# A change to a kernel

A Trainium2 kernel in Tile. Each change is traced through the code before it is run; then its result is given, and at the end why.

## The inputs

From the reference program:

~~~python
D_MODEL = 1024
BATCH = 1
SEQ = 256
DEPTH = 1
D_MIX = D_MODEL
D_A = D_MIX // 2
D_B = D_MIX - D_A
HEAD_CH = 64
N_HEADS_A = D_A // HEAD_CH
N_HEADS_B = D_B // HEAD_CH
CONV_A_WIDTH = 3
CONV_B_WIDTH = 31
D_IN = 3 * D_A + 2 * D_B
N_GROUPS = 4
EXPERTS_PER_GROUP = 8
N_EXPERTS = N_GROUPS * EXPERTS_PER_GROUP
TOP_K_IN_GROUP = 2
D_EXPERT = D_MODEL // 2
EPS = 1e-6
kernel_name = "hybrid_shortconv_conformer_hmoe_encoder"
_drawn_inputs = setup_inputs
def setup_inputs(seed: int = 0) -> dict:
    key = jax.random.key(seed)
    ks = jax.random.split(key, 20)
    f32 = jnp.float32
    nrm = lambda k, shape, scale: jax.random.normal(k, shape, f32) * scale
    L = DEPTH
    return {
        "x": jax.random.normal(ks[0], (BATCH, SEQ, D_MODEL), f32),
        "norm_mix_g": 1.0 + nrm(ks[1], (L, D_MODEL), 0.02),
        "w_in": nrm(ks[2], (L, D_MODEL, D_IN), D_MODEL ** -0.5),
        "conv_a_w": nrm(ks[3], (L, CONV_A_WIDTH, D_A), CONV_A_WIDTH ** -0.5),
        "conv_b_w": nrm(ks[4], (L, CONV_B_WIDTH, D_B), CONV_B_WIDTH ** -0.5),
        "conv_b_bias": nrm(ks[5], (L, D_B), 0.02),
        "ln_b_g": 1.0 + nrm(ks[6], (L, D_B), 0.02),
        "ln_b_b": nrm(ks[7], (L, D_B), 0.02),
        "beta_a": 1.0 + nrm(ks[8], (L, D_A), 0.02),
        "beta_b": 1.0 + nrm(ks[9], (L, D_B), 0.02),
        "w_out": nrm(ks[10], (L, D_MIX, D_MODEL), D_MIX ** -0.5),
        "norm_ffn_g": 1.0 + nrm(ks[11], (L, D_MODEL), 0.02),
        "w_route_group": nrm(ks[12], (L, D_MODEL, N_GROUPS), D_MODEL ** -0.5),
        "b_route_group": nrm(ks[13], (L, N_GROUPS), 0.01),
        "w_route_expert": nrm(ks[14], (L, D_MODEL, N_EXPERTS), D_MODEL ** -0.5),
        "b_route_expert": nrm(ks[15], (L, N_EXPERTS), 0.01),
        "w1": nrm(ks[16], (L, N_EXPERTS, D_MODEL, D_EXPERT), D_MODEL ** -0.5),
        "w3": nrm(ks[17], (L, N_EXPERTS, D_MODEL, D_EXPERT), D_MODEL ** -0.5),
        "w2": nrm(ks[18], (L, N_EXPERTS, D_EXPERT, D_MODEL), D_EXPERT ** -0.5),
        "norm_final_g": 1.0 + nrm(ks[19], (D_MODEL,), 0.02),
    }
def setup_inputs(seed=0):
    import zlib
    import numpy as np
    out = dict(_drawn_inputs(seed))
    spreads = {}
    factors = {'ln_b_g': 3.265,
     'ln_b_b': 3.61,
     'beta_a': 3.465,
     'beta_b': 3.23,
     'norm_ffn_g': 2.863,
     'b_route_group': 8.0,
     'b_route_expert': 4.232,
     'norm_final_g': 2.838}
    for name, (base, spread) in spreads.items():
        noise = np.random.default_rng([zlib.crc32(name.encode()), seed]).standard_normal(out[name].shape)
        drawn = base * np.exp(spread * noise) if base else spread * noise
        out[name] = __import__('jax').numpy.asarray(drawn.astype(out[name].dtype))
    for name, factor in factors.items():
        out[name] = (out[name] * factor).astype(out[name].dtype)
    return out
~~~

## The kernel

This version passes the check below.

~~~python
from contextlib import ExitStack
import concourse.bass as bass
import concourse.tile as tile
from concourse import mybir
from concourse.bass import ds
from concourse.masks import make_identity
from concourse._compat import with_exitstack
FT = mybir.dt.float32
FR = mybir.dt.float32r
BF = mybir.dt.bfloat16
I32 = mybir.dt.int32
U32 = mybir.dt.uint32
AF = mybir.ActivationFunctionType
OP = mybir.AluOpType
AX = mybir.AxisListType
PSUM = bass.MemoryType.PSUM
P = 128
T = 256
D = 1024
KD = D // P
CM = 512
NB = CM // P
E_ALL = 32
GRP = 4
EPG = E_ALL // GRP
F = 512
KF = F // P
CAP = 64
EPS = 1e-6
NEG = -1e30
BIG = 1024.0
RING = 22
WA, WB = 3, 31
HALO = (WB - 1) // 2
@with_exitstack
def encoder_kernel(ctx, tc, x, norm_mix_g, w_in, conv_a_w, conv_b_w, conv_b_bias, ln_b_g, ln_b_b,
                   beta_a, beta_b, w_out, norm_ffn_g, w_route_group, b_route_group,
                   w_route_expert, b_route_expert, w1, w3, w2, norm_final_g, out):
    nc = tc.nc
    PE, V, S, G = nc.tensor, nc.vector, nc.scalar, nc.gpsimd
    ring = ctx.enter_context(tc.tile_pool(name="ring", bufs=1))
    cst = ctx.enter_context(tc.tile_pool(name="cst", bufs=1))
    pacc = ctx.enter_context(tc.tile_pool(name="pacc", bufs=1, space=PSUM))
    ps = ctx.enter_context(tc.tile_pool(name="ps", bufs=2, space=PSUM))
    mixctx = ExitStack()
    mx = mixctx.enter_context(tc.tile_pool(name="mx", bufs=1))
    ctx.enter_context(tc.manual_schedule())
    stream = []
    w_in_v = w_in[0].rearrange("(p k) c -> p k c", k=KD)
    COL = {"i": 0, "b": 1, "c": 2, "v": 3, "g": 4}
    for h in range(2):
        for name in "gv":
            c0 = COL[name] * CM + 256 * h
            stream.append((("in", name, h), w_in_v[:, :, c0:c0 + 256]))
    for name in "cib":
        c0 = COL[name] * CM
        for h in range(2):
            stream.append((("in", name, h), w_in_v[:, 4 * h:4 * h + 4, c0:c0 + CM]))
    w_out_v = w_out[0].rearrange("(b p) d -> p b d", p=P)
    for j in range(4):
        stream.append((("out", j), w_out_v[:, 2 * j:2 * j + 2, :]))
    w1_v = w1[0].rearrange("e (p k) f -> e p k f", k=KD)
    w3_v = w3[0].rearrange("e (p k) f -> e p k f", k=KD)
    w2_v = w2[0].rearrange("e (p k) d -> e p k d", k=KF)
    NP = E_ALL // 2
    W = {"w1": (w1_v, 4), "w3": (w3_v, 4), "w2": (w2_v, 2)}
    seq = [(pr, nm) for pr in range(NP) for nm in ("w1", "w3", "w2") if pr < NP - 2 or nm != "w2"]
    for pr, nm in seq:
        wv, n = W[nm]
        for h in range(1 if (pr, nm) == (NP - 1, "w3") else 2):
            for e in (2 * pr, 2 * pr + 1):
                stream.append(((nm, e, h), wv[e][:, n * h:n * (h + 1), :]))
    for q in range(2):
        for e in (E_ALL - 2, E_ALL - 1):
            stream.append((("w3", e, 1 + q), w3_v[e][:, 4 + 2 * q:6 + 2 * q, :], ("w3", e), q * 1024))
    LAST2 = [(NP - 2, [(0, 256), (256, 256), (512, 256), (768, 256)]),
             (NP - 1, [(0, 256), (256, 256), (512, 256), (768, 128), (896, 128)])]
    COLS = LAST2[1][1]
    for i, c in [(0, 0), (1, 0), (0, 1), (1, 1), (0, 2), (0, 3), (1, 2), (1, 3), (1, 4)]:
        pr, (c0, n) = LAST2[i][0], LAST2[i][1][c]
        for e in (2 * pr, 2 * pr + 1):
            stream.append((("w2", e, c), w2_v[e][:, :, c0:c0 + n], ("w2", e, c0 // 512), c0 % 512 * KF))
    tiles, owner = {}, {}
    free = [(0, n) for n in range(RING)]
    order, shared = [1000], {}
    nxt, keep = [0], [0]
    def slot(key, dt=FT, name="wt"):
        free.sort()
        owner[key] = free.pop(0)[1]
        return ring.tile([P, 2048], dt, name=name, tag=f"w{owner[key]}")
    def done(*keys, rank=None):
        for key in keys:
            order[0] += 1
            free.append((rank or order[0], owner.pop(key)))
    def both(*keys):
        return [(w, key) for key in keys for w in ("hi", "lo")]
    def fill(upto=None, spare=None):
        spare = keep[0] if spare is None else spare
        while nxt[0] < (len(stream) if upto is None else upto):
            key, src, *part = stream[nxt[0]]
            own = part[0] if part else key
            if own not in shared:
                if len(free) <= spare:
                    break
                shared[own] = slot(own)
            o = part[1] if part else 0
            tv = shared[own][:, o:o + src.shape[1] * src.shape[2]].rearrange("p (a b) -> p a b", a=src.shape[1])
            nc.sync.dma_start(out=tv, in_=src)
            tiles[key] = tv
            nxt[0] += 1
    NPR = WB + WA + 5
    R_B, R_A, R_BIAS, R_LG, R_LB, R_BA, R_BB = 0, WB, WB + WA, WB + WA + 1, WB + WA + 2, WB + WA + 3, WB + WA + 4
    vb = mx.tile([P, NB, T], FT, name="vb")
    prow = vb.rearrange("p a b -> p (a b)")[0:NPR, 0:CM]
    s1 = slot("s1")
    ub = s1[:, 0:NB * (T + 2 * HALO)].rearrange("p (b t) -> p b t", b=NB)
    n = NB * (T + 2 * HALO)
    uab = [s1[:, n + i * (T + 2):n + (i + 1) * (T + 2)] for i in range(2)]
    rb = s1[:, 2048 - T:]
    s2 = slot("s2").rearrange("p (n t) -> p n t", t=T)
    g1 = cst.tile([P, KD], FT, name="g1")
    S.dma_start(out=g1, in_=norm_mix_g.rearrange("o (p k) -> (o p) k", k=KD))
    S.dma_start(out=prow[0:WB], in_=conv_b_w[0])
    S.dma_start(out=prow[R_A:R_A + WA], in_=conv_a_w[0])
    S.dma_start(out=prow[R_BA:R_BA + 1], in_=beta_a)
    S.dma_start(out=prow[R_BB:R_BB + 1], in_=beta_b)
    x1 = cst.tile([P, 2, D], FT, name="x1")
    xv = x[0].rearrange("(h p) d -> p h d", p=P)
    nc.sync.dma_start(out=x1[:, 0], in_=xv[:, 0])
    nc.sync.dma_start(out=x1[:, 1], in_=xv[:, 1])
    fill(2)
    for r, a in ((R_BIAS, conv_b_bias), (R_LG, ln_b_g), (R_LB, ln_b_b)):
        nc.sync.dma_start(out=prow[r:r + 1], in_=a)
    fill(4)
    epst = cst.tile([P, 1], FT, name="epst")
    V.memset(epst, EPS)
    warm = cst.tile([P, 1], FT, name="warm")
    S.activation(warm, epst, AF.Sqrt)
    ident = cst.tile([P, P], FT, name="ident")
    make_identity(nc, ident)
    NR = 8 + E_ALL
    g2 = cst.tile([P, KD], FT, name="g2")
    g2r = mx.tile([KD, P], FT, name="g2r")
    wr = cst.tile([P, KD, NR], FT, name="wr")
    brow = cst.tile([1, NR], FT, name="brow")
    V.memset(wr[:, :, GRP:8], 0.0)
    V.memset(brow[:, GRP:8], NEG)
    fill(10)
    nc.sync.dma_start(out=g2, in_=norm_ffn_g.rearrange("o (p k) -> (o p) k", k=KD))
    gf8 = cst.tile([KD, P], FT, name="gf8")
    nc.sync.dma_start(out=gf8, in_=norm_final_g.rearrange("(k p) -> k p", k=KD))
    nc.sync.dma_start(out=g2r, in_=norm_ffn_g.rearrange("o (k p) -> (o k) p", k=KD))
    nc.sync.dma_start(out=wr[:, :, 0:GRP], in_=w_route_group[0].rearrange("(k p) r -> p k r", k=KD))
    nc.sync.dma_start(out=wr[:, :, 8:NR], in_=w_route_expert[0].rearrange("(k p) r -> p k r", k=KD))
    nc.sync.dma_start(out=brow[:, 0:GRP], in_=b_route_group)
    nc.sync.dma_start(out=brow[:, 8:NR], in_=b_route_expert)
    fill(12)
    onesd = cst.tile([P, P], FT, name="onesd")
    V.memset(onesd, 1.0 / CM)
    hsel = cst.tile([P, 2], FT, name="hsel")
    V.memset(hsel, 0.0)
    for a in range(2):
        V.memset(hsel[64 * a:64 * a + 64, a:a + 1], 1.0 / 64.0)
    onerow = cst.tile([1, P], FT, name="onerow")
    V.memset(onerow, 1.0)
    ones_bf = cst.tile([P, P], BF, name="ones_bf")
    V.memset(ones_bf, 1.0)
    tri = cst.tile([P, P], BF, name="tri")
    G.memset(tri, 1.0)
    G.affine_select(out=tri, in_=tri, compare_op=OP.is_gt, fill=0.0, base=0,
                    pattern=[[1, P]], channel_multiplier=-1)
    iota = cst.tile([P, CAP], FT, name="iota")
    G.iota(iota, pattern=[[1, CAP]], base=0, channel_multiplier=0, allow_small_or_imprecise_dtypes=True)
    ioe = cst.tile([P, E_ALL], FT, name="ioe")
    G.iota(ioe, pattern=[[1, E_ALL]], base=0, channel_multiplier=0, allow_small_or_imprecise_dtypes=True)
    gid = cst.tile([P, GRP, EPG], FT, name="gid")
    G.iota(gid, pattern=[[1, GRP], [0, EPG]], base=0, channel_multiplier=0,
           allow_small_or_imprecise_dtypes=True)
    def acc_tiles():
        return [[pacc.tile([P, 512], FT, name=f"acc{a}{b}", tag=f"acc{a}{b}") for b in range(2)]
                for a in range(2)]
    ntmp = [0]
    def tmp():
        ntmp[0] += 1
        return s2[:, ntmp[0] % 8]
    hT = mx.tile([P, KD, T], FT, name="hT")
    ca, y, xT = hT[:, 0:NB], hT[:, NB:], hT
    ss = cst.tile([P, 2], FT, name="ss")
    r1 = cst.tile([P, 2], FT, name="r1")
    pt = [t for row in acc_tiles() for t in row]
    prb = ps.tile([P, T], FT, name="prb", tag="mm")
    for _ in range(14):
        PE.transpose(prb[:, 0:P], ident, ident)
    for h in range(2):
        jk = s1[:, 0:D]
        V.scalar_tensor_tensor(jk, x1[:, h], 1.0, x1[:, h], op0=OP.mult, op1=OP.mult, accum_out=ss[:, h:h + 1])
        xk = x1[:, h].rearrange("p (d k) -> p k d", k=KD)
        for k in range(KD):
            PE.transpose(pt[k // 2][:, (k % 2) * T + h * P:(k % 2) * T + h * P + P], xk[:, k], ident)
    S.activation(r1, ss, AF.Sqrt, bias=epst, scale=1.0 / D)
    V.reciprocal(r1, r1)
    for h in range(2):
        PE.transpose(prb[:, h * P:(h + 1) * P], r1[:, h:h + 1].to_broadcast([P, P]), ident)
    S.copy(rb, prb)
    for k in range(KD):
        V.scalar_tensor_tensor(hT[:, k], pt[k // 2][:, (k % 2) * T:(k % 2) * T + T], g1[:, k:k + 1], rb,
                               op0=OP.mult, op1=OP.mult)
    G.memset(ub[:, :, 0:HALO], 0.0)
    G.memset(ub[:, :, T + HALO:], 0.0)
    for ua in uab:
        G.memset(ua[:, 0:1], 0.0)
        G.memset(ua[:, T + 1:], 0.0)
    xhi = slot("xhi", FR, "xhi").rearrange("p (k t) -> p k t", k=KD)
    xlo = slot("xlo", FR, "xlo").rearrange("p (k t) -> p k t", k=KD)
    hi, lo = {}, {}
    gvh = slot("gvh", FR, "gvh").rearrange("p (n k c) -> p n k c", n=2, k=KD)
    gvl = slot("gvl", FR, "gvl").rearrange("p (n k c) -> p n k c", n=2, k=KD)
    def split_first(n, what):
        w = tiles["in", "gv"[n], 0][:, :, P:2 * P]
        if what == "hi":
            S.copy(gvh[:, n], w)
            hi["gv"[n]] = gvh[:, n]
        else:
            V.tensor_tensor(gvl[:, n], w, gvh[:, n].bitcast(FT), op=OP.subtract)
            lo["gv"[n]] = gvl[:, n]
    def split_hi(key):
        w = tiles[key]
        h_ = slot(("hi", key), FR, "whi").rearrange("p (a b) -> p a b", a=w.shape[1])
        S.copy(h_, w)
        hi[key] = h_
    def split_lo(key, rank, eng=G):
        w = tiles.pop(key)
        l_ = slot(("lo", key), FR, "wlo").rearrange("p (a b) -> p a b", a=w.shape[1])
        eng.tensor_tensor(l_, w, hi[key].bitcast(FT), op=OP.subtract)
        lo[key] = l_
        done(key, rank=rank)
    NPJ = [0]
    def proj(name, b, between=None):
        NPJ[0] += 1
        p = ps.tile([P, T], FT, name="pj", tag=("h", "mm")[NPJ[0] % 2])
        if name in "gv" and b < 2:
            n = [name] * KD
            sl = [(k, slice(0, P)) for k in range(KD)]
        elif name in "gv":
            n = [("in", name, b // 2)] * KD
            sl = [(k, slice(b % 2 * P, (b % 2 + 1) * P)) for k in range(KD)]
        else:
            n = [("in", name, k // 4) for k in range(KD)]
            sl = [(k % 4, slice(b * P, (b + 1) * P)) for k in range(KD)]
        if b == 0 and name in "gv":
            w = tiles["in", name, 0]
            for k in range(KD):
                PE.matmul(p, w[:, k, 0:P], hT[:, k], start=(k == 0), stop=(k == KD - 1))
            return p
        for k in range(KD):
            w = hi[n[k]][:, sl[k][0], sl[k][1]]
            PE.matmul(p, w, xhi[:, k], start=(k == 0), stop=False)
            PE.matmul(p, w, xlo[:, k], start=False, stop=False)
        if between:
            between()
        for k in range(KD):
            PE.matmul(p, lo[n[k]][:, sl[k][0], sl[k][1]], xhi[:, k], start=False, stop=(k == KD - 1))
        return p
    cacc = [pacc.tile([P, 512], FT, name=f"ca{b}", tag=f"acc0{b}") for b in range(2)]
    ready = [False] * NB
    prm = cst.tile([P, NB, NPR], FT, name="prm")
    def conv_one(b):
        a = cacc[b % 2][:, (b // 2) * T:(b // 2) * T + T]
        w = lambda j: prm[:, b, R_B + j:R_B + j + 1]
        V.tensor_scalar(a, ub[:, b, 0:T], w(0), prm[:, b, R_BIAS:R_BIAS + 1], op0=OP.mult, op1=OP.add)
        yield
        for j in range(1, WB):
            V.scalar_tensor_tensor(vb[:, b] if j == WB - 1 else a, ub[:, b, j:j + T], w(j), a,
                                   op0=OP.mult, op1=OP.add)
            yield
    def conv_b():
        run, nxt = [], 0
        while run or nxt < NB:
            while len(run) < 2 and nxt < NB and ready[nxt]:
                run.append(conv_one(nxt))
                nxt += 1
            if not run:
                yield False
                continue
            g = run.pop(0)
            if next(g, "end") != "end":
                run.append(g)
                yield True
    taps = conv_b()
    def run_taps(n):
        for _ in range(n):
            if next(taps, False) is False:
                return
    def sig(p):
        sg = tmp()
        S.activation(sg, p, AF.Sigmoid)
        return sg
    def val(b, sg):
        p = proj("v", b)
        V.tensor_tensor(ub[:, b, HALO:HALO + T], p, sg, op=OP.mult)
        ready[b] = True
    G_, V_, C_, I_, B_ = [[("in", n, h) for h in range(2)] for n in "gvcib"]
    pgt = proj("g", 0)
    split_first(0, "hi")
    for k in (0, 4):
        S.copy(xhi[:, k:k + 4], hT[:, k:k + 4])
        V.tensor_tensor(xlo[:, k:k + 4], hT[:, k:k + 4], xhi[:, k:k + 4].bitcast(FT), op=OP.subtract)
    split_first(0, "lo")
    split_first(1, "hi")
    split_first(1, "lo")
    sg = sig(pgt)
    pp = ps.tile([P, NB, NPR], FT, name="pp", tag="mm")
    for b in range(NB):
        PE.transpose(pp[:, b, :], prow[:, b * P:(b + 1) * P], ident[:NPR, :NPR])
    V.tensor_copy(prm, pp)
    val(0, sg)
    split_hi(G_[1])
    split_lo(G_[1], 23)
    run_taps(13)
    pgt = proj("g", 1)
    split_hi(V_[1])
    sg = sig(pgt)
    split_lo(V_[1], 28)
    val(1, sg)
    done(G_[0], V_[0], rank=17)
    done("gvh", "gvl", rank=22)
    fill(14)
    split_hi(C_[0])
    split_lo(C_[0], 32)
    run_taps(13)
    sg = sig(proj("g", 2))
    val(2, sg)
    split_hi(C_[1])
    split_lo(C_[1], 37)
    split_hi(I_[0])
    run_taps(13)
    sg = sig(proj("g", 3))
    val(3, sg)
    S.activation(warm, epst, AF.Sqrt)
    done(*both(G_[1], V_[1]), rank=35)
    split_lo(I_[0], 41)
    split_hi(I_[1])
    split_lo(I_[1], 46)
    split_hi(B_[0])
    split_lo(B_[0], 50)
    fill(spare=3)
    uas = {}
    def a_in(b):
        ai = tmp()
        S.copy(ai, proj("i", b))
        ua = uab[b % 2]
        G.tensor_tensor(ua[:, 1:T + 1], ai, ca[:, b], op=OP.mult)
        uas[b] = ua
    def a_conv(b):
        ua = uas.pop(b)
        for j in range(WA):
            t = y[:, b] if j == 0 else tmp()
            S.mul(t, ua[:, j:j + T], prm[:, b, R_A + j:R_A + j + 1])
            if j:
                G.tensor_tensor(y[:, b], y[:, b], t, op=OP.add)
    def a_out(b, between=None):
        V.tensor_tensor(y[:, b], proj("b", b, between), y[:, b], op=OP.mult)
    hst, sqh = {}, {}
    def head_stat(g0, b, first):
        if first:
            if b == 0:
                hst[g0] = ps.tile([P, NB, 2, 2], FT, name="hs", tag="mm")
            sqh[b] = tmp()
            S.activation(sqh[b], y[:, g0 + b], AF.Square)
            return
        for n in (b, b + 1):
            for h in range(2):
                PE.matmul(hst[g0][:, n, h], sqh[n][:, h * P:(h + 1) * P], hsel, start=True, stop=True)
    def head_factor(g0, b0, n, copy):
        rs = mx.tile([P, NB, 2, 2], FT, name="rs", bufs=2)
        S.activation(rs[:, 0:n], hst[g0][:, b0:b0 + n], AF.Sqrt, bias=epst)
        V.reciprocal(rs[:, 0:n], rs[:, 0:n])
        out_ = []
        for b in range(n):
            rx = tmp().rearrange("p (h a c) -> p h a c", h=2, a=2)
            copy[b](rx, rs[:, b, :, :, None].to_broadcast([P, 2, 2, 64]))
            out_.append(rx)
        return out_
    def head_bcast(*rxs):
        p = ps.tile([P, 2, T], FT, name="hb", tag="h")
        for i, rx in enumerate(rxs):
            for h in range(2):
                PE.transpose(p[:, i, h * P:(h + 1) * P], rx[:, h].rearrange("p a b -> p (a b)"), ident)
        return [p[:, i] for i in range(len(rxs))]
    for b in (0, 2):
        pc = []
        pc.append(proj("c", b, lambda: pc.append(None)))
        S.copy(ca[:, b], pc[-1])
        S.copy(ca[:, b + 1], proj("c", b + 1))
        if b == 0:
            split_hi(B_[1])
            split_lo(B_[1], 55)
    done(*both(*C_), rank=45)
    fill(spare=2)
    a_in(0)
    split_hi(("out", 2))
    a_in(1)
    split_hi(("out", 3))
    a_conv(0)
    a_in(2)
    a_conv(1)
    a_in(3)
    a_conv(2)
    done(*both(*I_), rank=56)
    fill(spare=2)
    run_taps(94 - 39)
    ascale = {}
    def a_head(b, n):
        for i, r in enumerate(head_factor(0, b, n, [S.copy] * n)):
            ascale[b + i] = r
    def a_scale(b0):
        for b, p in zip((b0, b0 + 1), head_bcast(ascale[b0], ascale[b0 + 1])):
            t = tmp()
            S.mul(t, p, prm[:, b, R_BA:R_BA + 1])
            G.tensor_tensor(y[:, b], y[:, b], t, op=OP.mult)
    acc1 = [pacc.tile([P, 512], FT, name=f"acc1{b}", tag=f"acc1{b}") for b in range(2)]
    accs = [None, acc1]
    def oproj_a(blk, h, nh):
        w = tiles["out", blk // 2][:, blk % 2, nh * 512:(nh + 1) * 512]
        PE.matmul(accs[h][nh], y[:, blk, h * P:(h + 1) * P], w, start=(blk == 0), stop=False)
    a_out(0)
    run_taps(5)
    a_out(1)
    head_stat(0, 0, True)
    a_conv(3)
    run_taps(7)
    head_stat(0, 1, True)
    a_out(2, lambda: head_stat(0, 0, False))
    a_head(0, 2)
    run_taps(8)
    a_out(3, lambda: a_scale(0))
    split_lo(("out", 2), 71)
    done(*both(*B_), "xhi", "xlo", rank=66)
    yhl = slot("yhl", FR, "yhl").rearrange("p (a b t) -> p a b t", a=2, b=NB)
    yhi, ylo = yhl[:, 0], yhl[:, 1]
    head_stat(0, 2, True)
    oproj_a(0, 1, 0)
    oproj_a(0, 1, 1)
    head_stat(0, 3, True)
    run_taps(6)
    head_stat(0, 2, False)
    a_head(2, 2)
    oproj_a(1, 1, 0)
    oproj_a(1, 1, 1)
    a_scale(2)
    split_lo(("out", 3), 78)
    run_taps(200)
    done("s1")
    mu = ps.tile([P, T], FT, name="mu", tag="mm")
    for b in range(NB):
        PE.matmul(mu, onesd, vb[:, b], start=(b == 0), stop=(b == NB - 1))
    fill()
    accs[0] = [pacc.tile([P, 512], FT, name=f"acc0{b}", tag=f"acc0{b}") for b in range(2)]
    rest = [(2, 1, 0), (2, 1, 1), (3, 1, 0), (3, 1, 1)] + [(blk, 0, nh) for blk in range(NB) for nh in range(2)]
    def more(n):
        for _ in range(n):
            if rest:
                oproj_a(*rest.pop(0))
    sqs = ca
    more(1)
    for b in range(NB):
        V.tensor_tensor(vb[:, b], vb[:, b], mu, op=OP.subtract)
        S.activation(sqs[:, b], vb[:, b], AF.Square)
    for b in range(1, NB):
        V.tensor_tensor(sqs[:, 0], sqs[:, 0], sqs[:, b], op=OP.add)
    more(2)
    va = ps.tile([P, 2], FT, name="va", tag="mm")
    for h in range(2):
        PE.matmul(va[:, h:h + 1], sqs[:, 0, h * P:(h + 1) * P], onesd[:, 0:1], start=True, stop=True)
    more(1)
    rv = mx.tile([P, 2], FT, name="rv")
    S.activation(rv, va, AF.Sqrt, bias=epst)
    S.activation(warm, epst, AF.Silu)
    V.reciprocal(rv, rv)
    prv = ps.tile([P, T], FT, name="prv", tag="mm")
    for h in range(2):
        PE.transpose(prv[:, h * P:(h + 1) * P], rv[:, h:h + 1].to_broadcast([P, P]), ident)
    more(2)
    hst[NB] = ps.tile([P, NB, 2, 2], FT, name="hs", tag="mm")
    for b in range(NB):
        V.tensor_tensor(vb[:, b], vb[:, b], prv, op=OP.mult)
        S.activation(vb[:, b], vb[:, b], AF.Silu, bias=prm[:, b, R_LB:R_LB + 1],
                     scale=prm[:, b, R_LG:R_LG + 1])
    S.activation(warm, epst, AF.Sqrt)
    for b in range(NB):
        sq = tmp()
        V.tensor_tensor(sq, vb[:, b], vb[:, b], op=OP.mult)
        for h in range(2):
            PE.matmul(hst[NB][:, b, h], sq[:, h * P:(h + 1) * P], hsel, start=True, stop=True)
    more(1)
    rsb = head_factor(NB, 0, NB, [V.tensor_copy, S.copy, V.tensor_copy, S.copy])
    more(1)
    for b in range(NB):
        if b % 2 == 0:
            hbs = head_bcast(rsb[b], rsb[b + 1])
        p = hbs[b % 2]
        V.scalar_tensor_tensor(vb[:, b], vb[:, b], prm[:, b, R_BB:R_BB + 1], p, op0=OP.mult, op1=OP.mult)
        S.copy(yhi[:, b], vb[:, b])
        V.tensor_tensor(ylo[:, b], vb[:, b], yhi[:, b].bitcast(FT), op=OP.subtract)
    more(8)
    done(("out", 0), ("out", 1), "s2")
    fill()
    def oproj(blk, h, c0, n):
        o = accs[h][c0 // 512][:, c0 % 512:c0 % 512 + n]
        ts_ = slice(h * P, (h + 1) * P)
        cs = slice(c0, c0 + n)
        wh = hi["out", 2 + blk // 2][:, blk % 2, cs]
        wl = lo["out", 2 + blk // 2][:, blk % 2, cs]
        PE.matmul(o, yhi[:, blk, ts_], wh, start=False, stop=False)
        PE.matmul(o, yhi[:, blk, ts_], wl, start=False, stop=False)
        PE.matmul(o, ylo[:, blk, ts_], wh, start=False, stop=(blk == NB - 1 and (c0 + n) % 512 == 0))
    lg = cst.tile([P, 2, NR], FT, name="lg")
    gm = cst.tile([P, 2, 8], FT, name="gm")
    gi = cst.tile([P, 2, 8], U32, name="gi")
    gf = cst.tile([P, 2], FT, name="gf")
    le = cst.tile([P, 2, E_ALL], FT, name="le")
    gidf = gid.rearrange("p a b -> p (a b)")
    em = cst.tile([P, 2, 8], FT, name="em")
    ei = cst.tile([P, 2, 8], U32, name="ei")
    ef = cst.tile([P, 2, 2], FT, name="ef")
    m1 = cst.tile([P, 2, E_ALL], FT, name="m1")
    m2 = cst.tile([P, 2, E_ALL], FT, name="m2")
    mb = cst.tile([P, 2, E_ALL], BF, name="mb")
    pm = cst.tile([P, 2, E_ALL], FT, name="pm")
    def route_a(h):
        V.max(gm[:, h], lg[:, h, 0:8])
        V.max_index(gi[:, h], gm[:, h], lg[:, h, 0:8])
        V.tensor_copy(gf[:, h:h + 1], gi[:, h, 0:1])
        V.tensor_scalar(le[:, h], gidf, gf[:, h:h + 1], NEG, op0=OP.not_equal, op1=OP.mult)
        V.tensor_tensor(le[:, h], le[:, h], lg[:, h, 8:NR], op=OP.add)
        V.max(em[:, h], le[:, h])
        V.max_index(ei[:, h], em[:, h], le[:, h])
    def route_b(h):
        V.tensor_copy(ef[:, h], ei[:, h, 0:2])
        V.tensor_scalar(m1[:, h], ioe, ef[:, h, 0:1], None, op0=OP.is_equal)
        V.scalar_tensor_tensor(mb[:, h], ioe, ef[:, h, 1:2], m1[:, h], op0=OP.is_equal, op1=OP.add)
        V.tensor_scalar(pm[:, h], mb[:, h], -BIG, BIG, op0=OP.mult, op1=OP.add)
    pg = ps.tile([P, KD], FT, name="pg", tag="mm")
    PE.transpose(pg, g2r, ident[:KD, :KD])
    V.tensor_tensor(wr, wr, pg[:, :, None].to_broadcast([P, KD, NR]), op=OP.mult)
    bb = cst.tile([P, NR], FT, name="bb")
    pbb = ps.tile([P, NR], FT, name="pbb", tag="mm")
    PE.matmul(pbb, onerow, brow, start=True, stop=True)
    S.copy(bb, pbb)
    r2 = cst.tile([P, 2], FT, name="r2")
    s4 = cst.tile([P, 2, 4], FT, name="s4")
    def residual(h, q, dve=False):
        sl = slice(q * 256, (q + 1) * 256)
        V.tensor_tensor(x1[:, h, sl], accs[h][q // 2][:, q % 2 * 256:q % 2 * 256 + 256], x1[:, h, sl], op=OP.add)
        if not dve:
            S.activation(vb[:, q], x1[:, h, sl], AF.Square, accum_out=s4[:, h, q:q + 1])
    def square(h, q):
        sl = slice(q * 256, (q + 1) * 256)
        V.scalar_tensor_tensor(vb[:, q], x1[:, h, sl], 1.0, x1[:, h, sl], op0=OP.mult, op1=OP.mult,
                               accum_out=s4[:, h, q:q + 1])
    def turn_x(h, q, copy):
        p = ps.tile([P, 2, P], FT, name="xtp", tag="h")
        for k in range(2):
            PE.transpose(p[:, k], x1[:, h, (2 * q + k) * P:(2 * q + k + 1) * P], ident)
        copy(xT[:, 2 * q:2 * q + 2, h * P:(h + 1) * P], p)
    def logits(h, q):
        hs = slice(h * P, (h + 1) * P)
        if q == 0:
            pls[h] = ps.tile([P, NR], FT, name="pl", tag="mm")
        for k in range(2 * q, 2 * q + 2):
            PE.matmul(pls[h], xT[:, k, hs], wr[:, k], start=(k == 0), stop=(k == KD - 1))
    def scale2(h):
        V.tensor_reduce(out=ss[:, h:h + 1], in_=s4[:, h], axis=AX.X, op=OP.add)
        S.activation(r2[:, h:h + 1], ss[:, h:h + 1], AF.Sqrt, bias=epst, scale=1.0 / D)
        V.reciprocal(r2[:, h:h + 1], r2[:, h:h + 1])
    def finish(h):
        V.scalar_tensor_tensor(lg[:, h], pls[h], r2[:, h:h + 1], bb, op0=OP.mult, op1=OP.add)
    pls = {}
    def onehot_half(g, pr, h, sc):
        for e in range(2):
            n = 2 * pr + e
            V.tensor_scalar(g[:, h, e * CAP:(e + 1) * CAP], iota, pm[:, h, n:n + 1], sc(h, n),
                            op0=OP.is_equal, op1=OP.mult)
    def oproj_b(h, c0, n, between=None):
        for blk in range(NB):
            oproj(blk, h, c0, n)
            if between and blk == 1:
                between()
    def add_b(h, c0, n):
        for q in range(c0 // 256, (c0 + n) // 256):
            residual(h, q)
    pos = ps.tile([P, 2, E_ALL], FT, name="pos", tag="mm")
    def slot_of(h):
        if h:
            PE.matmul(pos[:, 1], ones_bf, mb[:, 0], start=True, stop=False)
            PE.matmul(pos[:, 1], tri, mb[:, 1], start=False, stop=True)
        else:
            PE.matmul(pos[:, 0], tri, mb[:, 0], start=True, stop=True)
        V.tensor_tensor(pm[:, h], pos[:, h], pm[:, h], op=OP.add)
    oproj_b(0, 0, 512)
    add_b(0, 0, 512)
    oproj_b(0, 512, 512)
    add_b(0, 512, 512)
    turn_x(0, 0, S.copy)
    turn_x(0, 1, V.tensor_copy)
    scale2(0)
    oproj_b(1, 0, 512)
    add_b(1, 0, 512)
    turn_x(0, 2, S.copy)
    turn_x(0, 3, S.copy)
    logits(0, 0)
    logits(0, 1)
    def mid():
        logits(0, 2)
        logits(0, 3)
        finish(0)
        route_a(0)
        turn_x(1, 0, S.copy)
        turn_x(1, 1, S.copy)
    oproj_b(1, 512, 512, mid)
    residual(1, 2, True)
    residual(1, 3, True)
    turn_x(1, 2, S.copy)
    square(1, 2)
    turn_x(1, 3, V.tensor_copy)
    S.activation(vb[:, 3], x1[:, 1, 768:], AF.Square, accum_out=s4[:, 1, 3:4])
    scale2(1)
    for q in range(4):
        logits(1, q)
    route_b(0)
    finish(1)
    route_a(1)
    slot_of(0)
    done(*both(("out", 2), ("out", 3)), "yhl")
    gt0 = slot("gt0")[:, 0:4 * CAP].rearrange("p (h s) -> p h s", h=2)
    fill()
    dummy = ps.tile([P, P], FT, name="dummy", tag="h")
    for _ in range(16):
        PE.transpose(dummy, ident, ident)
    route_b(1)
    onehot_half(gt0, 0, 0, lambda h, n: r2[:, h:h + 1])
    slot_of(1)
    onehot_half(gt0, 0, 1, lambda h, n: r2[:, h:h + 1])
    mixctx.close()
    wk = ctx.enter_context(tc.tile_pool(name="wk", bufs=1))
    def onehot(pr, sc):
        g = wk.tile([P, 2, 2 * CAP], FT, name="gt", bufs=2)
        for h in range(2):
            onehot_half(g, pr, h, sc)
        return g
    def gather_half(xg, g, q):
        p = ps.tile([P, 4, P], FT, name="gp", tag="mm")
        for k in range(4):
            for h in range(2):
                xk = x1[:, h].rearrange("p (d k) -> p k d", k=KD)
                PE.matmul(p[:, k], xk[:, 4 * q + k], g[:, h], start=(h == 0), stop=(h == 1))
        V.tensor_tensor(xg[:, 4 * q:4 * q + 4], p,
                        g2[:, 4 * q:4 * q + 4, None].to_broadcast([P, 4, P]), op=OP.mult)
    def xg_tile():
        return wk.tile([P, KD, 2 * CAP], FT, name="xg")
    xgs = {0: xg_tile()}
    for q in range(2):
        gather_half(xgs[0], gt0, q)
    done("gt0")
    w12 = cst.tile([P, 2, 2], FT, name="w12")
    pe_ = cst.tile([P, 2, GRP], FT, name="pe_")
    psel = cst.tile([P, 2], FT, name="psel")
    ngm = cst.tile([P, 2], FT, name="ngm")
    nem = cst.tile([P, 2], FT, name="nem")
    V.tensor_scalar(ngm, gm[:, :, 0], -1.0, None, op0=OP.mult)
    V.tensor_scalar(nem, em[:, :, 0], -1.0, None, op0=OP.mult)
    for h in range(2):
        S.activation(pe_[:, h], lg[:, h, 0:GRP], AF.Exp, bias=ngm[:, h:h + 1], accum_out=psel[:, h:h + 1])
        S.activation(w12[:, h], em[:, h, 0:2], AF.Exp, bias=nem[:, h:h + 1])
    wsum = cst.tile([P, 2], FT, name="wsum")
    V.tensor_tensor(wsum, w12[:, :, 0], w12[:, :, 1], op=OP.add)
    V.tensor_tensor(wsum, wsum, psel, op=OP.mult)
    V.reciprocal(wsum, wsum)
    cw = cst.tile([P, 2, E_ALL], FT, name="cw")
    V.tensor_tensor(w12, w12, wsum[:, :, None].to_broadcast([P, 2, 2]), op=OP.mult)
    V.tensor_tensor(m2, mb, m1, op=OP.subtract)
    V.tensor_tensor(m2, m2, w12[:, :, 1:2].to_broadcast([P, 2, E_ALL]), op=OP.mult)
    V.tensor_tensor(m1, m1, w12[:, :, 0:1].to_broadcast([P, 2, E_ALL]), op=OP.mult)
    V.tensor_tensor(cw, m1, m2, op=OP.add)
    cnt = ps.tile([P, E_ALL], FT, name="cnt", tag="mm")
    PE.matmul(cnt, ones_bf, mb[:, 0], start=True, stop=False)
    PE.matmul(cnt, ones_bf, mb[:, 1], start=False, stop=True)
    cmax = cst.tile([P, 1], FT, name="cmax")
    V.tensor_reduce(out=cmax, in_=cnt, axis=AX.X, op=OP.max)
    cint = cst.tile([P, 1], I32, name="cint")
    V.tensor_copy(cint, cmax)
    accm = acc_tiles()
    def spread(g, gw=None):
        p = ps.tile([P, 2, P], FT, name="gwp", tag="mm")
        for h in range(2):
            PE.transpose(p[:, h], g[:, h], ident)
        gw = wk.tile([P, 2, P], FT, name="gw") if gw is None else gw
        S.copy(gw, p)
        return gw
    acts = {}
    def hidden(pr, nms=("w1", "w3"), meanwhile={}):
        xg = xgs[pr]
        sl = None
        for nm in nms:
            p = ps.tile([P, F], FT, name="ph", tag="h")
            for k in range(KD):
                for e in range(2):
                    if pr == NP - 1 and nm == "w3" and k >= 4:
                        w = tiles[nm, 2 * pr + e, k // 2 - 1][:, k % 2]
                    else:
                        w = tiles[nm, 2 * pr + e, k // 4][:, k % 4]
                    PE.matmul(p[e * CAP:(e + 1) * CAP], xg[:, k, e * CAP:(e + 1) * CAP], w,
                              start=(k == 0), stop=(k == KD - 1))
                if k % 4 == 3 and (nm, 2 * pr, k // 4) in owner:
                    done(*[(nm, 2 * pr + e, k // 4) for e in range(2)])
                    fill()
                if k % 4 == 3 and (nm, k // 4) in meanwhile:
                    meanwhile[nm, k // 4]()
            if nm == "w1":
                acts[pr] = wk.tile([P, F], FT, name="sl", bufs=1)
                S.activation(acts[pr], p, AF.Silu)
        if "w3" in nms:
            V.tensor_tensor(acts[pr], p, acts[pr], op=OP.mult)
        return acts[pr]
    def turn(a, at=None):
        p = ps.tile([P, KF, P], FT, name="tp", tag="mm")
        ak = a.rearrange("p (f k) -> p k f", k=KF)
        for k in range(KF):
            PE.transpose(p[:, k], ak[:, k], ident)
        at = wk.tile([P, KF, P], FT, name="at") if at is None else at
        V.tensor_copy(at, p)
        return at
    def down(pr, at):
        pn = [ps.tile([P, 512], FT, name="yp", tag="mm") for _ in range(2)]
        for kh in range(2):
            for nh in range(2):
                for k in (2 * kh, 2 * kh + 1):
                    for e in range(2):
                        w = tiles["w2", 2 * pr + e, kh]
                        PE.matmul(pn[nh][e * CAP:(e + 1) * CAP], at[:, k, e * CAP:(e + 1) * CAP],
                                  w[:, k % 2, nh * 512:(nh + 1) * 512], start=(k == 0), stop=(k == KF - 1))
            done(*[("w2", 2 * pr + e, kh) for e in range(2)])
            fill()
        ys = []
        for nh in range(2):
            ysb = wk.tile([P, 512], FT, name="ysb", bufs=2)
            S.copy(ysb, pn[nh])
            ys.append(ysb)
        return ys
    def combine(pr, gw, ys):
        for h in range(2):
            for nh in range(2):
                PE.matmul(accm[h][nh], gw[:, h], ys[nh], start=(pr == 0), stop=(pr == NP - 3))
    def general():
        top = nc.values_load(cint[0:1, 0:1], min_val=0, max_val=T)
        with tc.If(top > CAP):
            gen = slot("gen")
            cr, cr2 = [gen[:, i * 2 * E_ALL:(i + 1) * 2 * E_ALL].rearrange("p (h e) -> p h e", h=2) for i in range(2)]
            dg2 = gen[:, 1024:1024 + 2 * P].rearrange("p (h t) -> p h t", h=2)
            V.tensor_scalar(cr, pm, float(CAP), None, op0=OP.is_ge)
            V.tensor_tensor(cr, cr, cw, op=OP.mult)
            tT = slot("tT").rearrange("p (k t) -> p k t", k=KD)
            for h in range(2):
                V.tensor_scalar(dg2[:, h], ident, r2[:, h:h + 1], None, op0=OP.mult)
                xk = x1[:, h].rearrange("p (d k) -> p k d", k=KD)
                for k in range(KD):
                    p = ps.tile([P, P], FT, name="ftp", tag="mm")
                    PE.matmul(p, xk[:, k], dg2[:, h], start=True, stop=True)
                    V.tensor_scalar(tT[:, k, h * P:(h + 1) * P], p, g2[:, k:k + 1], None, op0=OP.mult)
            with tc.For_i(0, E_ALL) as e:
                def fetch(wv, k, n):
                    ts = []
                    for h in range(2):
                        tv = slot((k, n, len(owner))).rearrange("p (a b) -> p a b", b=n)
                        nc.sync.dma_start(out=tv, in_=wv[ds(e, 1)][0][:, h * (k // 2):(h + 1) * (k // 2), :])
                        ts.append(tv)
                    return ts
                f1 = fetch(w1_v, KD, F)
                f3 = fetch(w3_v, KD, F)
                f2 = fetch(w2_v, KF, D)
                for h in range(2):
                    hs = []
                    for f in (f1, f3):
                        p = ps.tile([P, F], FT, name="fh", tag="h")
                        for k in range(KD):
                            PE.matmul(p, tT[:, k, h * P:(h + 1) * P], f[k // 4][:, k % 4],
                                      start=(k == 0), stop=(k == KD - 1))
                        hs.append(p)
                    sl = gen[:, 256:256 + F]
                    S.activation(sl, hs[0], AF.Silu)
                    a = sl
                    V.scalar_tensor_tensor(a, hs[1], cr[:, h, 0:1], sl, op0=OP.mult, op1=OP.mult)
                    at = turn(a, gen[:, 1536:].rearrange("p (k t) -> p k t", k=KF))
                    for nh in range(2):
                        p = ps.tile([P, 512], FT, name="fy", tag="mm")
                        for k in range(KF):
                            PE.matmul(p, at[:, k], f2[k // 2][:, k % 2, nh * 512:(nh + 1) * 512],
                                      start=(k == 0), stop=(k == KF - 1))
                        sl_ = slice(nh * 512, (nh + 1) * 512)
                        V.tensor_tensor(x1[:, h, sl_], p, x1[:, h, sl_], op=OP.add)
                V.tensor_copy(cr2[:, :, 0:E_ALL - 1], cr[:, :, 1:E_ALL])
                V.tensor_copy(cr[:, :, 0:E_ALL - 1], cr2[:, :, 0:E_ALL - 1])
    prev = None
    for pr in range(NP - 1):
        gn = onehot(pr + 1, lambda h, n: r2[:, h:h + 1])
        gs = onehot(pr, lambda h, n: cw[:, h, n:n + 1])
        keep[0] = 2 * int(pr == NP - 3)
        if pr < NP - 2:
            a = hidden(pr, meanwhile={("w1", 1): lambda: combine(*prev)} if prev else {})
            xgs[pr + 1] = xg_tile()
            if prev is None:
                gather_half(xgs[1], gn, 0)
            gw = spread(gs)
            at = turn(a)
            for q in range(0 if prev is not None else 1, 2):
                gather_half(xgs[pr + 1], gn, q)
            prev = (pr, gw, down(pr, at))
        else:
            combine(*prev)
            xl = slot("xl")
            xg = xgs[pr + 1] = slot("xgl")[:, 0:KD * 2 * CAP].rearrange("p (k s) -> p k s", k=KD)
            gfb = xl[:, D:]
            def gains_bcast(nh):
                p = ps.tile([P, 512], FT, name="gfp", tag="mm")
                for k in range(4):
                    PE.matmul(p[:, k * P:(k + 1) * P], ident[0:KD, 4 * nh + k:4 * nh + k + 1].to_broadcast([KD, P]),
                              gf8, start=True, stop=True)
                S.copy(gfb[:, nh * 512:(nh + 1) * 512], p)
            def mid():
                gather_half(xg, gn, 1)
                gsl.append(onehot(pr + 1, lambda h, n: cw[:, h, n:n + 1]))
            gsl = []
            a = hidden(pr, meanwhile={("w1", 1): lambda: gather_half(xg, gn, 0), ("w3", 0): mid})
            gw = spread(gs)
            gwl = spread(gsl[0], xl[:, 0:2 * P].rearrange("p (h t) -> p h t", h=2))
            gains_bcast(0)
            gains_bcast(1)
    ats = []
    hidden(NP - 1, ("w1",), {("w1", 0): lambda: ats.append(turn(a))})
    general()
    S.activation(warm, epst, AF.Sqrt)
    for h in range(2):
        for nh in range(2):
            sl = slice(nh * 512, (nh + 1) * 512)
            V.tensor_tensor(x1[:, h, sl], accm[h][nh], x1[:, h, sl], op=OP.add)
    a = hidden(NP - 1, ("w3",))
    atl = turn(a, xl[:, 2 * P:2 * P + KF * P].rearrange("p (k t) -> p k t", k=KF))
    s6 = cst.tile([P, 2, len(COLS)], FT, name="s6")
    xo = slot("xo").rearrange("p (h d) -> p h d", h=2)
    ysl = slot("ysl").rearrange("p (i n) -> p i n", n=256)
    def down_col(i, c, at):
        pr, cols = LAST2[i]
        n = cols[c][1]
        p = ps.tile([P, n], FT, name="yp", tag="mm")
        for k in range(KF):
            for e in range(2):
                PE.matmul(p[e * CAP:(e + 1) * CAP], at[:, k, e * CAP:(e + 1) * CAP],
                          tiles["w2", 2 * pr + e, c][:, k], start=(k == 0), stop=(k == KF - 1))
        ysb = ysl[:, 2 * (c % 4) + i, 0:n]
        S.copy(ysb, p)
        return ysb
    pls = {}
    def combine_a(c, ysb):
        for h in range(2):
            pool, tag = (pacc, f"acc{h}{c % 2}") if c < 4 else (ps, "h")
            pls[c, h] = pool.tile([P, COLS[c][1]], FT, name="last", tag=tag)
            PE.matmul(pls[c, h], gw[:, h], ysb, start=True, stop=False)
    def combine_b(c, ysb):
        c0, n = COLS[c]
        sl = slice(c0, c0 + n)
        for h in range(2):
            PE.matmul(pls[c, h], gwl[:, h], ysb, start=False, stop=True)
            V.tensor_tensor(x1[:, h, sl], pls[c, h], x1[:, h, sl], op=OP.add)
            if h and c == len(COLS) - 1:
                V.scalar_tensor_tensor(gwl[:, h], x1[:, h, sl], 1.0, x1[:, h, sl], op0=OP.mult, op1=OP.mult,
                                       accum_out=s6[:, h, c:c + 1])
            else:
                S.activation(xo[:, 0, sl], x1[:, h, sl], AF.Square, accum_out=s6[:, h, c:c + 1])
    def gains(c):
        c0, n = COLS[c]
        V.tensor_tensor(xo[:, 1, c0:c0 + n], x1[:, 1, c0:c0 + n], gfb[:, c0:c0 + n], op=OP.mult)
    yb, ya = {}, {}
    for c in range(2):
        ya[c] = down_col(0, c, ats[0])
        if c:
            combine_b(c - 1, yb[c - 1])
        yb[c] = down_col(1, c, atl)
        combine_a(c, ya[c])
    ya[2] = down_col(0, 2, ats[0])
    combine_b(1, yb[1])
    gains(0)
    ya[3] = down_col(0, 3, ats[0])
    combine_a(2, ya[2])
    combine_a(3, ya[3][:, 0:128])
    combine_a(4, ya[3][:, 128:256])
    gains(1)
    yb[2] = down_col(1, 2, atl)
    yb[3] = down_col(1, 3, atl)
    combine_b(2, yb[2])
    yb[4] = down_col(1, 4, atl)
    combine_b(3, yb[3])
    combine_b(4, yb[4])
    gains(2)
    V.tensor_reduce(out=ss, in_=s6, axis=AX.X, op=OP.add)
    S.activation(r2, ss, AF.Sqrt, bias=epst, scale=1.0 / D)
    gains(len(COLS) - 2)
    gains(len(COLS) - 1)
    V.reciprocal(r2, r2)
    ov = out[0].rearrange("(h p) d -> p h d", p=P)
    for c0, n in ((0, 256), (256, 256), (512, 512)):
        sl = slice(c0, c0 + n)
        V.scalar_tensor_tensor(x1[:, 0, sl], x1[:, 0, sl], r2[:, 0:1], gfb[:, sl], op0=OP.mult, op1=OP.mult)
        nc.sync.dma_start(out=ov[:, 0, sl], in_=x1[:, 0, sl])
        S.mul(x1[:, 1, sl], xo[:, 1, sl], r2[:, 1:2])
        nc.sync.dma_start(out=ov[:, 1, sl], in_=x1[:, 1, sl])
_INS = ["x", "norm_mix_g", "w_in", "conv_a_w", "conv_b_w", "conv_b_bias", "ln_b_g", "ln_b_b",
        "beta_a", "beta_b", "w_out", "norm_ffn_g", "w_route_group", "b_route_group",
        "w_route_expert", "b_route_expert", "w1", "w3", "w2", "norm_final_g"]
_OUTS = [((1, 256, 1024), "float32")]
def kernel(**inputs):
    import numpy as _np
    import concourse.bacc as _bacc
    import concourse.tile as _tile
    from concourse.bass_utils import run_bass_kernel_spmd as _run
    nc = _bacc.Bacc("TRN2", target_bir_lowering=False, num_devices=1)
    arrays, args = {}, []
    for name in _INS:
        a = _np.ascontiguousarray(inputs[name])
        arrays[f"in_{name}_dram"] = a
        args.append(nc.dram_tensor(f"in_{name}_dram", a.shape, mybir.dt.from_np(a.dtype), kind="ExternalInput").ap())
    for i, (shape, dtype) in enumerate(_OUTS):
        dt = mybir.dt.from_np(_np.dtype(dtype))
        args.append(nc.dram_tensor(f"out_{i}_dram", shape, dt, kind="ExternalOutput").ap())
    with _tile.TileContext(nc) as tc:
        encoder_kernel(tc, *args)
    r = _run(nc, [arrays], core_ids=[0])
    got = tuple(r.results[0][f"out_{i}_dram"] for i in range(len(_OUTS)))
    return got[0]
~~~

## The check

Each version is built for the chip and then run in the instruction-level simulator with its race detector on. The run must end, and the outputs must be finite and agree with the reference within bounds. A version can fail by a data race, a semaphore race, a deadlock, NaN or inf, wrong values, a read of memory that it has not written, or a refusal by the build. The simulator fills memory that was never written with NaN and refuses most reads of bytes that still belong to an earlier tile. Tile gives a tile its slot at its first write; tiles of one tag take their slots in the order in which the code first writes them, while other ready work may be reordered; a deadlock over slots is found when the kernel is built. The race detector takes semaphore waits and drains, with what follows from them, as order. Queue order serves between TensorE's matmuls and transposes, except in the row-tile case below; on another engine it does not order a compute instruction's write after an earlier compute instruction's read, whatever the distance. It also counts as data races, when nothing orders them, two engines on one PSUM bank and 32-partition quadrant, reads included; two matmuls from different row tiles of one tiling mode into one bank and quadrant; and two Pool instructions in which different Q7 cores both read or both write the same 16 partitions, the cores being counted from each operand's start partition. A wait on an engine's compute instruction covers its earlier compute instructions. Most reads of SBUF or PSUM bytes last written under another tensor's name are refused, padding included.

## Change 1, to the kernel above

~~~diff
--- before.py
+++ after.py
@@ -67,19 +67,23 @@
     seq = [(pr, nm) for pr in range(NP) for nm in ("w1", "w3", "w2") if pr < NP - 2 or nm != "w2"]
     for pr, nm in seq:
         wv, n = W[nm]
-        for h in range(1 if (pr, nm) == (NP - 1, "w3") else 2):
+        for h in range(2 if (pr, nm) != (NP - 1, "w3") else 0):
             for e in (2 * pr, 2 * pr + 1):
                 stream.append(((nm, e, h), wv[e][:, n * h:n * (h + 1), :]))
-    for q in range(2):
-        for e in (E_ALL - 2, E_ALL - 1):
-            stream.append((("w3", e, 1 + q), w3_v[e][:, 4 + 2 * q:6 + 2 * q, :], ("w3", e), q * 1024))
     LAST2 = [(NP - 2, [(0, 256), (256, 256), (512, 256), (768, 256)]),
              (NP - 1, [(0, 256), (256, 256), (512, 256), (768, 128), (896, 128)])]
     COLS = LAST2[1][1]
-    for i, c in [(0, 0), (1, 0), (0, 1), (1, 1), (0, 2), (0, 3), (1, 2), (1, 3), (1, 4)]:
-        pr, (c0, n) = LAST2[i][0], LAST2[i][1][c]
-        for e in (2 * pr, 2 * pr + 1):
-            stream.append((("w2", e, c), w2_v[e][:, :, c0:c0 + n], ("w2", e, c0 // 512), c0 % 512 * KF))
+    W3 = [(0, 4), (4, 2), (6, 2)]
+    for i, c in [(2, 0), (0, 0), (2, 1), (2, 2), (0, 1), (1, 0), (0, 2), (0, 3), (1, 1), (1, 2), (1, 3), (1, 4)]:
+        for e in range(2):
+            if i == 2:
+                k0, n = W3[c]
+                e += E_ALL - 2
+                stream.append((("w3", e, c), w3_v[e][:, k0:k0 + n, :], ("w3", e, k0 // 4), k0 % 4 * F))
+            else:
+                pr, (c0, n) = LAST2[i][0], LAST2[i][1][c]
+                e += 2 * pr
+                stream.append((("w2", e, c), w2_v[e][:, :, c0:c0 + n], ("w2", e, c0 // 512), c0 % 512 * KF))
     tiles, owner = {}, {}
     free = [(0, n) for n in range(RING)]
     order, shared = [1000], {}
@@ -752,6 +756,7 @@
             for nh in range(2):
                 PE.matmul(accm[h][nh], gw[:, h], ys[nh], start=(pr == 0), stop=(pr == NP - 3))
     def general():
+        before = set(owner)
         top = nc.values_load(cint[0:1, 0:1], min_val=0, max_val=T)
         with tc.If(top > CAP):
             gen = slot("gen")
@@ -800,6 +805,7 @@
                         V.tensor_tensor(x1[:, h, sl_], p, x1[:, h, sl_], op=OP.add)
                 V.tensor_copy(cr2[:, :, 0:E_ALL - 1], cr[:, :, 1:E_ALL])
                 V.tensor_copy(cr[:, :, 0:E_ALL - 1], cr2[:, :, 0:E_ALL - 1])
+        done(*[key for key in owner if key not in before])
     prev = None
     for pr in range(NP - 1):
         gn = onehot(pr + 1, lambda h, n: r2[:, h:h + 1])
@@ -843,8 +849,6 @@
         for nh in range(2):
             sl = slice(nh * 512, (nh + 1) * 512)
             V.tensor_tensor(x1[:, h, sl], accm[h][nh], x1[:, h, sl], op=OP.add)
-    a = hidden(NP - 1, ("w3",))
-    atl = turn(a, xl[:, 2 * P:2 * P + KF * P].rearrange("p (k t) -> p k t", k=KF))
     s6 = cst.tile([P, 2, len(COLS)], FT, name="s6")
     xo = slot("xo").rearrange("p (h d) -> p h d", h=2)
     ysl = slot("ysl").rearrange("p (i n) -> p i n", n=256)
@@ -880,24 +884,28 @@
         c0, n = COLS[c]
         V.tensor_tensor(xo[:, 1, c0:c0 + n], x1[:, 1, c0:c0 + n], gfb[:, c0:c0 + n], op=OP.mult)
     yb, ya = {}, {}
-    for c in range(2):
-        ya[c] = down_col(0, c, ats[0])
-        if c:
-            combine_b(c - 1, yb[c - 1])
-        yb[c] = down_col(1, c, atl)
-        combine_a(c, ya[c])
+    def after_first():
+        ya[0] = down_col(0, 0, ats[0])
+    a = hidden(NP - 1, ("w3",), {("w3", 0): after_first})
+    combine_a(0, ya[0])
+    atl = turn(a, xl[:, 2 * P:2 * P + KF * P].rearrange("p (k t) -> p k t", k=KF))
+    ya[1] = down_col(0, 1, ats[0])
+    yb[0] = down_col(1, 0, atl)
+    combine_a(1, ya[1])
     ya[2] = down_col(0, 2, ats[0])
+    combine_b(0, yb[0])
+    ya[3] = down_col(0, 3, ats[0])
+    combine_a(2, ya[2])
+    combine_a(4, ya[3][:, 128:256])
+    yb[1] = down_col(1, 1, atl)
+    yb[2] = down_col(1, 2, atl)
     combine_b(1, yb[1])
     gains(0)
-    ya[3] = down_col(0, 3, ats[0])
-    combine_a(2, ya[2])
     combine_a(3, ya[3][:, 0:128])
-    combine_a(4, ya[3][:, 128:256])
+    yb[3] = down_col(1, 3, atl)
+    yb[4] = down_col(1, 4, atl)
+    combine_b(2, yb[2])
     gains(1)
-    yb[2] = down_col(1, 2, atl)
-    yb[3] = down_col(1, 3, atl)
-    combine_b(2, yb[2])
-    yb[4] = down_col(1, 4, atl)
     combine_b(3, yb[3])
     combine_b(4, yb[4])
     gains(2)
~~~

### Trace

1. Hunks in order.
 - Stream: the plain loop no longer emits any `w3` entry for pair 15. A single tail list now interleaves `w3` of pair 15 (`i == 2`) with the `w2` columns of pairs 14 and 15. It touches the ring slots, the `shared` owners and the `tiles` keys.
 - `general()`: records `before = set(owner)` and afterwards calls `done` on the keys added inside.
 - The `hidden(NP - 1, ("w3",))` call and the `turn` into `atl` are removed from ahead of `s6`, `xo`, `ysl`.
 - Tail: `hidden` now runs with `after_first` at `("w3", 0)`, and the `down_col`, `combine_a`, `combine_b`, `gains` calls are reordered. It touches PSUM tags `h`, `mm`, `acc00` to `acc11`, the eight slices of `ysl`, `xl`, and `xo`.

2. Stream keys and offsets. `W3 = [(0, 4), (4, 2), (6, 2)]`. For c=0, key and owner are both `("w3", 30, 0)` at offset 0, 4*512 = 2048 elements, a full slot. For c=1, key `("w3", 30, 1)` has owner `("w3", 30, 1)`, offset 0, 1024 elements. For c=2, key `("w3", 30, 2)` has owner `("w3", 30, 6//4 = 1)`, offset 2*512 = 1024, ending at 2048. `hidden` reads `tiles[nm, e, k // 2 - 1][:, k % 2]` for k=4..7: indices 1,1,2,2 with sub-rows 0,1,0,1. For k<4 it reads index 0, sub-row k. Every read names the right rows, and `e += E_ALL - 2` gives 30 and 31.

3. Is every `w2` column still loaded? The list holds (0,0),(0,1),(0,2),(0,3) and (1,0) to (1,4), the same nine as before. Owners and offsets are computed by the same expression: (1,4) has c0=896, owner half 1, offset 384*4 = 1536, length 4*128 = 512, ending at 2048. Nothing is lost.

4. Does the ring still hold out? With `keep` at 2 in pair 13, after its `down` the ring has 20 stream slots held and 2 free. From pair 14: `w1` 4, `w3` 4, pair 15 `w1` 4, making 12. The new tail adds (2,0): 14; (0,0): 16; (2,1): 18; (2,2) and (0,1) share; (1,0): 20. The next entry, (0,2), needs a new slot and `fill` breaks at `len(free) <= spare`. `xl` and `xgl` then take the two free slots.
 In `hidden(14)`, `w1` at k=3 frees 2, which go to (0,2); (0,3) and (1,1) share. At k=7 two more go to (1,2), and (1,3), (1,4) share. The stream is finished. `w3` frees 4, then `hidden(15, ("w1",))` frees 4: eight free.

5. `general()` takes `gen`, `tT` and six fetches, exactly eight, so `free.pop(0)` never meets an empty list. Formerly the slots for `xo` and `ysl` came from pair 15's `w3` halves, released by `hidden`. Now `xo = slot("xo")` precedes that call; is the list empty there? The new `done(*[key for key in owner if key not in before])` returns all eight. The list is built before any `owner.pop`, so the dictionary is not altered while it is walked, and the fetch keys differ by `len(owner)`. The lowest ranks go to `xo` (slot of `gen`) and `ysl` (slot of `tT`).

6. Reusing a slot first written inside `tc.If` is new for SBUF. Does something order `xo` after `gen`? The tags are the same `w{n}`, with `bufs=1`, so the new tile waits for the old tile's release, which depends on all its accessors. The kernel already crosses that boundary with PSUM: `ftp`, `fh`, `fy` in the conditional use tags `mm` and `h`, and `ph` and `tp` follow outside. The semaphores are generated, none written by hand. The six fetch slots are not taken by anyone later. On the untaken branch `gen` is not written, and `xo` and `ysl` are each written before they are read: `S.copy(ysb, p)`, the `Square` into `xo[:, 0]`, the product into `xo[:, 1]`.

7. Releases inside `hidden`. At k=3 `("w3", 30, 0)` is in `owner` and is freed after its last matmul. At k=7 the test now meets `("w3", 30, 1)`, formerly absent since the owner was `("w3", 30)`. Would it free a slot still to be read? Its c=2 half was read at k=6 and 7, before this point for both e, since the test follows the inner loop. `fill()` has nothing left to load.

8. `after_first` at k=3: `down_col(0, 0, ats[0])` puts matmuls between k=3 and k=4 of the open `ph` groups. `ph` is tag `h`; the new tile is tag `mm`, another bank. A `first_mm` clears only its own bank, so the sums in `ph` survive. `ats[0]` was written by `turn(a)` during the `w1` pass; `ya`, `down_col` and `ysl` are defined before the call, and `("w2", 28, 0)` and `("w2", 29, 0)` are loaded.

9. PSUM tags in the tail. `combine_a(0)` takes `acc00` and `acc10`, whose `accm` readers, the adds into `x1`, are traced earlier. `combine_a(1)` takes `acc01`, `acc11`. `combine_a(2)` wants `acc00`, `acc10` again: `combine_b(0)` comes before it. `combine_a(3)` wants `acc01`, `acc11`: `combine_b(1)` comes before it. `combine_a(4)` takes both `h` slots; the `w3` product in `hidden` has read `ph`, and nothing asks for `h` later. Each `mm` tile is evacuated by its own `S.copy` or `V.tensor_copy` before the second one after it. No tile's first write waits on a release traced later, so no cycle over slots appears.

10. `ysl` slices: index 2*(c%4)+i gives 0,2,4,6 for `ya` and 1,3,5,7 for `yb[0..3]`; `yb[4]` returns to 1. `combine_b(0, yb[0])`, its reader, stands well ahead of `down_col(1, 4, atl)`, and the write after read is tracked. `ya[3]` in slice 6 is read by `combine_a(4)` and later `combine_a(3)`, with no writer between.

11. Values. Each of `combine_a` and `combine_b` runs once for c=0..4, with a before b. `gains(c)` follows `combine_b(c)` for all five. All ten `s6` columns are written before the reduction. `combine_b(4)` overwrites `gwl[:, 1]` with squares, after its own matmul and as the last `combine_b`. `atl` in `xl[:, 256:768]` is written before `down_col(1, 0, atl)` and is disjoint from `gwl` and `gfb`. The fp32 sums keep the same order per element.

12. No fault found. The riskiest access is the first write of `xo` and `ysl` into slots last given inside the conditional; the shared tag with `bufs=1` and the `done` line close it. The forecast is a pass, with the small doubt resting on how the conditional's releases are carried out of it.

Verdict before the run: it passes the check (chance of passing: 89 in 100).

### Result

The version passed the check.

## Why change 1 passed

A near version deadlocked:

~~~text
DeadlockException: Deadlock detected!
Tile last_3585 (needed by I-3586, InstMatmult from kernel.py::871) is waiting for a slot of tag 'acc01' of pool 'pacc' (bufs=1); all of that tag's slots are held by last_3541.
If the tiles on a line above must be live at the same time, raise bufs= for their tag or give some of them another tag.
  line 942, in kernel: with _tile.TileContext(nc) as tc:
~~~

From that version to this one:

~~~diff
--- before.py
+++ after.py
@@ -897,10 +897,10 @@
     ya[3] = down_col(0, 3, ats[0])
     combine_a(2, ya[2])
+    combine_a(4, ya[3][:, 128:256])
     yb[1] = down_col(1, 1, atl)
-    combine_a(3, ya[3][:, 0:128])
-    combine_a(4, ya[3][:, 128:256])
     yb[2] = down_col(1, 2, atl)
     combine_b(1, yb[1])
     gains(0)
+    combine_a(3, ya[3][:, 0:128])
     yb[3] = down_col(1, 3, atl)
     yb[4] = down_col(1, 4, atl)
~~~

The place that could most easily break is the order of the tail calls on the PSUM tags of `pacc`, which has `bufs=1`. In `combine_a` the tag is `f"acc{h}{c % 2}"` for `c < 4`, so columns 1 and 3 share `acc01` and `acc11`. `combine_a(1, ya[1])` opens `pls[1, h]`. Its last reader is the `V.tensor_tensor` in `combine_b(1, yb[1])`, and only then can the slot be released.

The passing version calls `combine_b(1, yb[1])`, then `gains(0)`, then `combine_a(3, ya[3][:, 0:128])`, so each new tile finds its slot free. Columns 0 and 2 likewise have `combine_b(0, yb[0])` ahead of `combine_a(2, ya[2])`.

The near version called `combine_a(3, ...)` straight after `yb[1]`, before `combine_b(1, yb[1])`. The message shows the result: `last_3585` waits for `acc01`, held by `last_3541`. Those are the tiles of columns 3 and 1 for h=0, the only two that the code names `last` under that tag. The release needs a read that comes later in the code, and that read needs the matmul of `combine_b(1)`, which `tc.manual_schedule()` keeps behind the waiting matmul on TensorE, so the wait never ends. `combine_a(4, ...)` may stand early because it takes tag `h` of `ps`.

The deciding rule, one slot per tag held until its last access while `tc.manual_schedule()` keeps the written order, comes from the message and the code. The near version yields no program, so nothing reaches a chip.

The trace in hindsight. The forecast was right. Step 9 decided it: it paired each reuse of an `acc` tag with the earlier reader, including "`combine_b(1)` comes before it", which is the very order the near version broke.

The ring count stands: 12, 14, 16, 18, 20 slots, then a stop at two free, and eight free before `general()`, which takes eight.

The open doubt of step 12, how releases leave the conditional, is settled for the check: the build and the run accept `xo` and `ysl` in slots last given inside `tc.If`. That step rested on builder behaviour not printed. Whether the branch `top > CAP` was taken is not shown by the result.

To carry over. When calls that open and close accumulators are reordered over tags with one slot, and `tc.manual_schedule()` fixes the order in which each engine issues them, check that the last reader of each tile precedes, in code order, the first write of the next tile of that tag.
